# A change to a kernel

A Trainium2 kernel in Tile. Each change is traced through the code before it is run; then its result is given, and at the end why.

## The inputs

From the reference program:

~~~python
D_MODEL = 1024
BATCH = 1
SEQ = 512
DEPTH = 2
GRID_W = 64
CTX_LEN = 256
N_BRANCH = 4
BRANCH_W = D_MODEL // 2
CONV_W = 3
MLSTM_HEADS = 4
MLSTM_HD = BRANCH_W // MLSTM_HEADS
MLSTM_CHUNK = 64
POOL_WINDOWS = (2, 4, 8, 16)
POOL_GW = BRANCH_W // len(POOL_WINDOWS)
ATT_HEAD_DIM = 64
ATT_Q_HEADS = BRANCH_W // ATT_HEAD_DIM
ATT_KV_HEADS = 2
ATT_WINDOW = 128
ATT_BLOCK = 128
ROPE_BASE = 10000.0
SC_W = BRANCH_W
D_FF = 2816
EPS = 1e-6
SPLITS = (BRANCH_W, BRANCH_W, BRANCH_W, BRANCH_W, 4 * MLSTM_HEADS,
          BRANCH_W,
          ATT_Q_HEADS * ATT_HEAD_DIM, ATT_KV_HEADS * ATT_HEAD_DIM, ATT_KV_HEADS * ATT_HEAD_DIM,
          SC_W, SC_W, SC_W,
          N_BRANCH * D_MODEL)
IN_WIDTH = sum(SPLITS)
kernel_name = 'hybrid_mlstm_pool_swa_conv_diffusion_block'
_drawn_inputs = setup_inputs
def setup_inputs(seed: int = 0) -> dict:
    key = jax.random.key(seed)
    ks = jax.random.split(key, 20)
    D = D_MODEL
    nrm = lambda k, shape, s: jax.random.normal(k, shape, jnp.float32) * s
    x = nrm(ks[0], (BATCH, SEQ, D), 1.0)
    c = nrm(ks[1], (BATCH, D), 1.0)
    ctx = nrm(ks[2], (BATCH, CTX_LEN, D), 1.0)
    c_ctx = nrm(ks[3], (D,), 1.0)
    w_mod = nrm(ks[4], (DEPTH, D, 6 * D), 0.5 * D ** -0.5)
    b_mod = nrm(ks[5], (DEPTH, 6 * D), 0.01)
    norm_g = 1.0 + nrm(ks[6], (DEPTH, 4, D), 0.05)
    w_in = nrm(ks[7], (DEPTH, D, IN_WIDTH), D ** -0.5)
    mlstm_qk_conv = nrm(ks[8], (DEPTH, CONV_W, 2 * BRANCH_W), CONV_W ** -0.5)
    in_bias = nrm(ks[9], (DEPTH, 2, MLSTM_HEADS), 0.1)
    f_bias = jnp.linspace(3.0, 6.0, MLSTM_HEADS)[None, None] + nrm(ks[10], (DEPTH, 2, MLSTM_HEADS), 0.1)
    mlstm_gate_bias = jnp.concatenate([in_bias, f_bias], axis=1)
    pool_w = nrm(ks[11], (DEPTH, len(POOL_WINDOWS), POOL_GW, POOL_GW), POOL_GW ** -0.5)
    pool_scale = 1.0 + nrm(ks[12], (DEPTH, BRANCH_W), 0.05)
    attn_sink = nrm(ks[13], (DEPTH, ATT_Q_HEADS), 0.5)
    sconv_w = nrm(ks[14], (DEPTH, CONV_W, SC_W), CONV_W ** -0.5)
    w_branch = nrm(ks[15], (DEPTH, N_BRANCH, BRANCH_W, D), BRANCH_W ** -0.5)
    w_out = nrm(ks[16], (DEPTH, D, D), D ** -0.5)
    ffn_up = nrm(ks[17], (DEPTH, D, 2 * D_FF), D ** -0.5)
    ffn_conv = nrm(ks[18], (DEPTH, CONV_W, 2 * D_FF), CONV_W ** -0.5)
    ffn_down = nrm(ks[19], (DEPTH, D_FF, D), D_FF ** -0.5)
    return {'x': x, 'c': c, 'ctx': ctx, 'c_ctx': c_ctx, 'w_mod': w_mod, 'b_mod': b_mod, 'norm_g': norm_g,
            'w_in': w_in, 'mlstm_qk_conv': mlstm_qk_conv, 'mlstm_gate_bias': mlstm_gate_bias,
            'pool_w': pool_w, 'pool_scale': pool_scale, 'attn_sink': attn_sink, 'sconv_w': sconv_w,
            'w_branch': w_branch, 'w_out': w_out, 'ffn_up': ffn_up, 'ffn_conv': ffn_conv, 'ffn_down': ffn_down}
def setup_inputs(seed=0):
    import zlib
    import numpy as np
    out = dict(_drawn_inputs(seed))
    spreads = {}
    factors = {}
    for name, (base, spread) in spreads.items():
        noise = np.random.default_rng([zlib.crc32(name.encode()), seed]).standard_normal(out[name].shape)
        drawn = base * np.exp(spread * noise) if base else spread * noise
        out[name] = jnp.asarray(drawn.astype(out[name].dtype))
    for name, factor in factors.items():
        out[name] = (out[name] * factor).astype(out[name].dtype)
    return out
~~~

## The kernel

This version passes the check below. Parts that the changes do not touch are left out, as marked.

~~~python
import math
from itertools import cycle
from contextlib import ExitStack
import concourse.bass as bass
import concourse.tile as tile
from concourse import mybir
from concourse.bass import ds, ts
from concourse._compat import with_exitstack
F32 = mybir.dt.float32
F32R = mybir.dt.float32r
AF = mybir.ActivationFunctionType
ALU = mybir.AluOpType
AX = mybir.AxisListType
PSUM = bass.MemoryType.PSUM
P = 128
ARENA = 121 * 256
RATE_GATES = (1, 1.2)
RATE_MOD = 0.25
FIRST_GATES = (9, 18)
GATE_STOPS = (8, 16)
KV_CUT = (512, 256)
EDGES = (0, 4, 8, 12, 15, 18, 22)
DOWN_ROWS = 4
DOWN_AHEAD = 1
LAST_DOWN = 4
PLAIN = 3
RATE_MOD1 = 0.4
D = 1024
KC = 8
TX = 512
TC = 256
T = 768
NT = 6
HM = 4
DFF = 2816
NF = DFF // P
EPS = 1e-6
O_Q, O_K, O_V, O_O, O_G, O_P = 0, 512, 1024, 1536, 2048, 2064
# ... lines 39 to 41 left out
def block_kernel(
# ... lines 43 to 48 left out
    w_mod,
# ... lines 50 to 62 left out
    ffn_down,
# ... lines 64 to 69 left out
):
    nc = tc.nc
    PE, ACT, DVE, POOL = nc.tensor, nc.scalar, nc.vector, nc.gpsimd
    uid = [0]
    def nm(s):
        uid[0] += 1
        return f"{s}_{uid[0]}"
    def pool(name, side):
        return tc.alloc_tile_pool(name=nm(name), bufs=1, side=side)
    def t(p, shape, tag, dt=F32, bufs=1):
        return p.tile(shape, dt, tag=tag, name=nm(tag), bufs=bufs)
    class Arena:
        def __init__(self, base, words):
            self.base = base
            self.free = [[0, words, 0]]
            self.clock = 0
        def take(self, n, top=False):
            n = (n + 7) // 8 * 8
            if top:
# ... lines 89 to 91 left out
                off = f[0] + f[1]
                self.free = [f for f in self.free if f[1] > 0]
                return off, n
# ... lines 95 to 116 left out
            _, i, k = best
            off = self.free[i][0]
# ... lines 119 to 126 left out
    class Pool:
        def __init__(self, top=False):
            self.tags = {}
            self.top = top
        def tile(self, shape, dt, tag, name=None, bufs=1):
            n = math.prod(shape[1:])
            slots = self.tags.setdefault(tag, [])
            if len(slots) < bufs:
                s = arena.take(n, self.top)
            else:
                s = slots.pop(0)
                assert s[1] >= n, tag
            slots.append(s)
            return at(name, shape, dt, arena.base + 4 * s[0])
        def place(self, tag):
            return arena.base + 4 * self.tags[tag][-1][0]
        def release(self, *tags):
            for tg in tags or list(self.tags):
                for s in self.tags.pop(tg):
                    arena.give(*s)
# ... lines 147 to 149 left out
    base = nc.sbuf_base - 4 * words
    perm = pool("perm", "left")
    def at(name, shape, dt, off):
        return nc.alloc_sbuf_tensor_at(nm(name), shape, dt, offset=off).ap()
# ... lines 154 to 157 left out
    slots = {
        "raw": [ring + 4096 * i for i in range(RAW)],
        "wh": [ring + 4096 * (RAW + i) for i in range(WH)],
    }
    def slot(kind):
        s = slots[kind].pop(0)
        slots[kind].append(s)
        return s
    def more_slots(raw):
        for _ in range(raw):
            slots["raw"].append(arena.base + 4 * arena.take(1024)[0])
    class Lent:
        def __init__(self, **counts):
            self.got = []
            for kind, n in counts.items():
                for _ in range(n):
                    piece = arena.take(1024)
                    off = arena.base + 4 * piece[0]
                    slots[kind].insert(0, off)
                    self.got.append((kind, off, piece))
        def back(self):
            for kind, off, piece in self.got:
                slots[kind].remove(off)
                arena.give(*piece)
    cuts = []
    def psum(**tags):
        cuts.append((tags, tc.alloc_tile_pool(name=nm("psum"), bufs=1, space=PSUM)))
    psum(mm=2)
    psum(b2=1, b1=2)
# ... lines 187 to 193 left out
    def b1():
        return pst("b1", 512)
# ... lines 196 to 200 left out
    ident = t(perm, [P, P], "ident")
    nc.scalar.dma_start(ident, k_ident)
    mhalf = t(perm, [P, 1], "mhalf")
    POOL.memset(mhalf, -0.5)
    sel = t(perm, [P, 2, 2], "sel")
    POOL.memset(sel, 0.0)
    POOL.memset(sel[:, 0, 0:1], 1.0)
    POOL.memset(sel[:, 1, 1:2], 1.0)
    selr = t(perm, [P, 2, 2], "selr", F32R)
    ACT.copy(selr, sel)
    lnc = t(perm, [P, 1], "lnc")
    POOL.memset(lnc, -0.5 * math.log(P) - 2.0 * math.log(2.0))
    one = t(perm, [P, 1], "one")
    POOL.memset(one, 1.0)
    warm = t(perm, [P, 1], "warm")
    ACT.activation(warm, one, AF.Tanh)
    cps = b1()
    PE.transpose(cps[:, 0:16], crow, ident[0:16, 0:16])
    cc = t(perm, [P, 2, KC], "cc")
    DVE.tensor_copy(cc.rearrange("p v k -> p (v k)"), cps[:, 0:16])
    cth = t(perm, [P, 2, KC], "cth")
    ACT.activation(cth, cc, AF.Tanh, scale=0.5)
    DVE.scalar_tensor_tensor(cth, cth, 1.0, cc, op0=ALU.add, op1=ALU.mult)
    sc = t(perm, [P, KC, 2], "sc")
    DVE.tensor_scalar(sc.rearrange("p k v -> p v k"), cth, 0.5, None, op0=ALU.mult)
    gates_d = [tc.dram_tile([32, P, T if i == 0 else TX], F32, name=f"gates{i}") for i in range(2)]
    gdram = tc.dram_tile([2, 2, 2, D], F32, name="gdram")
# ... lines 228 to 239 stand in the diff
        raw = at("raw", [P, 1024], F32, off)
        nc.sync.dma_start(raw.rearrange("p (k c) -> p k c", k=k), src)
        return raw, off
    ahead = {}
    def wcols(l, w, col):
        if (l, col) in ahead and w.tensor.name == w_in.tensor.name:
            return ahead.pop((l, col))
        return split(load(w[:, col : col + P].rearrange("(k p) c -> p k c", p=P), KC))
    def umap(part, q):
        a, b = {0: (0, TX), 1: (TX, T), None: (0, T)}[part]
        return [(UL if q else UH)[:, k, a:b] for k in range(KC)]
# ... lines 251 to 256 left out
    def proj_steps(ps, wh, wl, uh, ul, n, off, sps, stops=(), parts=1):
        passes = []
        for c in range(parts):
            ks = range(c * n // parts, (c + 1) * n // parts)
            passes += [(wh, (uh, ul)[q], i) for i in ks for q in range(2)] + [(wl, uh, i) for i in ks]
        for pi, (w, u, i) in enumerate(passes):
            lw = w[:, off(i) : off(i) + P]
            s, e = pi == 0, pi == 3 * n - 1
            for part, c0, c1 in sps:
                o = TX * (part or 0)
                r = u[part][i][:, c0 - o : c1 - o]
                PE.matmul(ps[:, c0:c1], lhsT=lw, rhs=r, start=s, stop=e)
            if pi + 1 in stops:
                yield
    def proj(*args):
        for _ in proj_steps(*args):
            pass
    def fm_steps(wts, ps, sps, stops=(), parts=1):
        u = [{sp[0]: umap(sp[0], q) for sp in sps} for q in range(2)]
        return proj_steps(ps, *wts, u[0], u[1], KC, lambda i: i * P, sps, stops, parts)
    def fm(l, w, col, hc, place=mm):
        wts = wcols(l, w, col)
        ps = wide(place(), hc)
        for _ in fm_steps(wts, ps, even(hc)):
            pass
        return ps
    def fms(l, w, cols, cut, on, mid):
        wts = [wcols(l, w, col) for col, _ in cols]
        pss = [b2() if i == 2 else mm() for i in range(len(cols))]
        sps = spans(True, any(hc for _, hc in cols), cut)
        n = 0
        for i, sp in enumerate(sps):
            if i == len(sps) - 1:
                for _ in mid:
                    pass
            for wt, ps, (col, hc) in zip(wts, pss, cols):
                if sp[0] == 1 and not hc:
                    continue
                for _ in fm_steps(wt, ps, [sp], range(0, 24, 4), 2 if l == 0 and col < 4880 else 1):
# ... lines 296 to 299 left out
    def params(l, q):
        prow = perm.tile([P, P], F32, tag="prow", name=nm("prow"), bufs=1)
        q.dma_start(prow[0:48, :], b_mod[l].rearrange("(r q) -> r q", q=P))
        q.dma_start(prow[48:80, :], norm_g[l].rearrange("n (k q) -> (n k) q", q=P))
        q.dma_start(prow[80:104, :], qk_conv[l].rearrange("n (k q) -> (n k) q", q=P))
        q.dma_start(prow[104:116, :], sconv_w[l].rearrange("n (k q) -> (n k) q", q=P))
        q.dma_start(prow[116:120, :], pool_scale[l].rearrange("(k q) -> k q", q=P))
        ps = b1()
        PE.transpose(ps[:, 0:120], prow[0:120, :], ident[0:120, 0:120])
        pc = perm.tile([P, 120], F32, tag="pcol", name=nm("pcol"), bufs=2)
        DVE.tensor_copy(pc, ps[:, 0:120])
        sk = perm.tile([P, 8], F32, tag="sink", name=nm("sink"), bufs=2)
        q.dma_start(sk, attn_sink[l].partition_broadcast(P))
        return pc, sk
    def conv_params(l):
        fc = perm.tile([P, 132], F32, tag="fcol", name=nm("fcol"), bufs=2)
        fr = ffn_conv[l].rearrange("n (k q) -> (n k) q", q=P)
        for i in range(2):
            fro = perm.tile([66, P], F32, tag="prow", name=nm("frow"), bufs=1)
            nc.sync.dma_start(fro, fr[66 * i : 66 * (i + 1), :])
            ps = b1()
            PE.transpose(ps[:, 0:66], fro, ident[0:66, 0:66])
            DVE.tensor_copy(fc[:, 66 * i : 66 * (i + 1)], ps[:, 0:66])
        return fc
    pcs = {}
    halves = (slice(0, D // 2), slice(D // 2, D))
    mods = [perm.tile([P, 6, KC, 2], F32, tag="mod", name=nm("mod"), bufs=2) for _ in range(2)]
    def mod_finish(l, ch, row, md, ks=slice(0, KC)):
        pc = pcs[l][0]
        ps = b1()
        for k in range(KC)[ks]:
            PE.transpose(
                ps[:, 2 * k : 2 * k + 2],
                row[k // 4][0:2, (k % 4) * P : (k % 4 + 1) * P],
                ident[0:2, 0:2],
            )
        mc = mods[l][:, ch, ks]
        shape = [P, len(range(KC)[ks]), 2]
        DVE.tensor_tensor(
            mc,
            ps[:, 0:16].rearrange("p (k v) -> p k v", v=2)[:, ks],
            pc[:, ch * 8 : ch * 8 + 8][:, ks].unsqueeze(2).to_broadcast(shape),
            op=ALU.add,
        )
        if ch in (1, 4):
            g = pc[:, 48 + (0 if ch == 1 else 16) :][:, 0:8][:, ks]
            DVE.scalar_tensor_tensor(mc, mc, 1.0, g.unsqueeze(2).to_broadcast(shape), op0=ALU.add, op1=ALU.mult)
        elif ch in (2, 5):
            g = pc[:, 48 + (8 if ch == 2 else 24) :][:, 0:8]
            gc = md.tile([P, 2, KC], F32, tag="gc", name=nm("gc"), bufs=1)
            DVE.tensor_tensor(
                gc.rearrange("p v k -> p k v"), mc, g.unsqueeze(2).to_broadcast([P, KC, 2]), op=ALU.mult
            )
            ps2 = b1()
            PE.transpose(ps2[0:16, 0:P], gc.rearrange("p v k -> p (v k)"), ident)
            gr = md.tile([16, P], F32, tag="gr", name=nm("gr"), bufs=1)
            DVE.tensor_copy(gr, ps2[0:16, 0:P])
            nc.sync.dma_start(gdram[l, ch // 3].rearrange("v (k q) -> (v k) q", q=P), gr)
    def mod_dve(l, ch, md, bufs=2):
        vs = (0, 1) if (l == 0 or ch < 2) else (0,)
        row = []
        for hf in range(2):
            acc = {v: md.tile([P, 512], F32, tag=f"macc{v}", name=nm("macc"), bufs=1) for v in vs}
            for k2 in range(4):
                mr = md.tile([P, 2, 512], F32, tag="mraw", name=nm("mraw"), bufs=bufs)
                nc.sync.dma_start(
                    mr,
                    w_mod[l, k2 * 256 : (k2 + 1) * 256, ch * D + hf * 512 : ch * D + (hf + 1) * 512].rearrange(
                        "(k p) c -> p k c", p=P
                    ),
                )
                for kk in range(2):
                    k = 2 * k2 + kk
                    for v in vs:
                        if k == 0:
                            DVE.tensor_scalar(acc[v], mr[:, kk], sc[:, k, v : v + 1], None, op0=ALU.mult)
                        else:
                            DVE.scalar_tensor_tensor(
                                acc[v], mr[:, kk], sc[:, k, v : v + 1], acc[v], op0=ALU.mult, op1=ALU.add
                            )
                if k2 == 1:
                    yield
            ps = b1()
            hi = at("mh", [P, 2, 512], F32R, md.place("mraw"))
            for i, v in enumerate(vs):
                lo = at("ml", [P, 512], F32R, md.place(f"macc{v}"))
                ACT.copy(hi[:, v], acc[v])
                POOL.tensor_sub(lo, acc[v], hi[:, v].bitcast(F32))
                for m in (hi[:, v], lo):
                    PE.matmul(
                        ps[0:2, :],
                        lhsT=selr[:, v, :],
                        rhs=m,
                        start=i == 0 and m is not lo,
                        stop=i == len(vs) - 1 and m is lo,
                    )
            r = md.tile([2, 512], F32, tag="mrow", name=nm("mrow"), bufs=2)
            ACT.copy(r, ps[0:2, :])
            row.append(r)
            yield
        mod_finish(l, ch, row, md)
    def mod_load(tag, ch, hf, k2, md):
        mr = md.tile([P, 2, 512], F32, tag=tag, name=nm(tag), bufs=4)
        nc.sync.dma_start(
            mr,
            w_mod[0, k2 * 256 : (k2 + 1) * 256, ch * D + hf * 512 : ch * D + (hf + 1) * 512].rearrange(
                "(k p) c -> p k c", p=P
            ),
        )
        return mr
    def mod_row(ch, hf, ps, md):
        r = md.tile([2, 512], F32, tag=f"row{ch}", name=nm("mrow"), bufs=2)
        ACT.copy(r, ps[0:2, :])
        mod_finish(0, ch, {hf: r}, md, slice(4 * hf, 4 * hf + 4))
    def mod_first(ch, hf, md):
        acc = [md.tile([P, 512], F32, tag=f"macc{v}", name=nm("macc"), bufs=1) for v in range(2)]
        for k2 in range(4):
            mr = mod_load("mraw", ch, hf, k2, md)
            for kk in range(2):
                k = 2 * k2 + kk
                for v in range(2):
                    if k == 0:
                        DVE.tensor_scalar(acc[v], mr[:, kk], sc[:, k, v : v + 1], None, op0=ALU.mult)
                    else:
                        DVE.scalar_tensor_tensor(
                            acc[v], mr[:, kk], sc[:, k, v : v + 1], acc[v], op0=ALU.mult, op1=ALU.add
                        )
            yield
        ps = b1()
        for v in range(2):
            PE.matmul(ps[0:2, :], lhsT=sel[:, v, :], rhs=acc[v], start=v == 0, stop=v == 1)
        mod_row(ch, hf, ps, md)
        yield
    def mod_pe(ch, hf, md):
        ps = b1()
        for k2 in range(4):
            mr = mod_load("praw", ch, hf, k2, md)
            for kk in range(2):
                k = 2 * k2 + kk
                PE.matmul(ps[0:2, :], lhsT=sc[:, k, :], rhs=mr[:, kk], start=k == 0, stop=k == KC - 1)
            yield
        mod_row(ch, hf, ps, md)
    def square(np_, ss, src):
        sq = np_.tile([P, D // 2], F32, tag="sq", name=nm("sq"), bufs=2)
        ACT.activation(sq, src, AF.Square, scale=D**-0.5, accum_out=ss)
    def rstd(s0, s1):
        ms = small("ms", 1, 6)
        POOL.tensor_scalar(ms, s0, s1, EPS, op0=ALU.add, op1=ALU.add)
        r = small("rs", 1, 6)
        POOL.tensor_tensor(r, ms, mhalf, op=ALU.pow)
        return r
    def to_u(np_, l, which, j0, xns, ks=range(KC), inplace=None):
# ... lines 452 to 454 left out
        a, b = mods[l][:, 3 * which + 1], mods[l][:, 3 * which]
        for k in ks:
            ps = b1()
            for i, xn in enumerate(xns):
                PE.transpose(ps[:, i * P : (i + 1) * P], xn[:, k * P : (k + 1) * P], ident)
            src, uh, ul = ps[:, 0:n], UH[:, k, o : o + n], UL[:, k, o : o + n]
            if inplace is None:
# ... lines 462 to 469 left out
    def gains(np_, l, which, hc):
        gs = []
        for part in range(2 if hc else 1):
            g = np_.tile([P, D], F32, tag=f"gt{part}", name=nm("gt"), bufs=1)
# ... lines 474 to 504 left out
    def gate_prep(l, gp, cols):
# ... lines 506 to 520 left out
        ps = mm()
# ... lines 522 to 533 left out
        def row(tag, n=T):
# ... lines 535 to 545 left out
        DVE.scalar_tensor_tensor(lf, lf, 0.0, t1, op0=ALU.min, op1=ALU.subtract)
        m = row("m")
        DVE.tensor_tensor_scan(m, lf, ig, 0.0, op0=ALU.add, op1=ALU.max)
# ... lines 549 to 552 left out
        DVE.tensor_tensor_scan(b, keep, lf, 0.0, op0=ALU.mult, op1=ALU.add)
# ... lines 554 to 557 left out
        mp = row("mp", NT)
# ... lines 559 to 573 left out
        DVE.tensor_tensor(v3(t2), v3(rr), mp.unsqueeze(2).to_broadcast([R, NT, P]), op=ALU.add)
# ... lines 575 to 590 left out
        ps = mm()
# ... lines 592 to 607 left out
    def attention(l, ap, pools, kept, ys, pc, sk, mid):
# ... lines 609 to 642 left out
        for jq in range(4):
# ... lines 644 to 653 left out
            for i in range(6 if hc else 4):
# ... lines 655 to 698 left out
                def finish(i=i, jq=jq, g=g, kts=kts, pt=pt):
# ... lines 700 to 711 left out
                    for k0 in range(0, len(kts), 2):
                        kk = kts[k0 : k0 + 2]
# ... lines 714 to 731 left out
                    lo = bp.tile([64, 256], F32, tag="avl", name=nm("avl"), bufs=1)
# ... lines 733 to 745 left out
    def mlstm_head(l, h, cols, pc, ml, ct, hml):
# ... lines 747 to 749 left out
        def conv_silu(col, f, tag, c):
            w = T if c else TX
            ps = fm(l, w_in[l], col, c)
            cv = ct.tile([P, T], F32, tag="ct", name=nm("cv"), bufs=2)
# ... lines 754 to 761 left out
        k2 = conv_silu(O_K + h * P, 4 + h, "k2", True)
        ps = fm(l, w_in[l], O_V + h * P, True)
# ... lines 764 to 785 left out
        for d in range(2):
# ... lines 787 to 792 left out
            POOL.affine_select(
# ... lines 794 to 798 left out
                base=0,
# ... lines 800 to 877 left out
        ps = fm(l, w_in[l], O_O + h * P, hc)
# ... lines 879 to 890 left out
    def put_ys(ys, f, src, hc):
        for part, (a, b) in enumerate(((0, TX), (TX, T))):
            if part == 1 and not hc:
                continue
            h, lo = ys[part][0][f], ys[part][1][f]
# ... lines 896 to 914 left out
    def merge(l, nb, ys, acc, ct, first, kept, last=False):
# ... lines 916 to 944 left out
    def sconv_branch(l, ys, pc, ct):
        hc = l == 0
        n = T if hc else TX
        for f in range(4):
            pss = []
            for o in (O_S10, O_S11, O_S9):
                ps = fm(l, w_in[l], o + f * P, hc)
                if o == O_S10:
                    z = ct.tile([P, T], F32, tag="pd", name=nm("z"))
                    ACT.copy(z[:, 0:n], ps[:, 0:n])
                elif o == O_S11:
                    DVE.tensor_mul(z[:, 0:n], ps[:, 0:n], z[:, 0:n])
                    cv = ct.tile([P, T], F32, tag="sa", name=nm("zc"))
                    dwconv(cv, z, [pc[:, 104 + 4 * i + f :][:, 0:1] for i in range(3)], hc)
                else:
                    DVE.tensor_mul(cv[:, 0:n], ps[:, 0:n], cv[:, 0:n])
                    put_ys(ys, f, cv, hc)
                yield
    def pool_branch(l, ys, pc, ct):
# ... lines 964 to 966 left out
        for g in range(4):
            ps = fm(l, w_in[l], O_P + g * P, hc)
            pd = ct.tile([P, WD], F32, tag="pd", name=nm("pd"))
            POOL.memset(pd[:, 0:16], 0.0)
            POOL.memset(pd[:, 528:544], 0.0)
            ACT.copy(pd[:, 16:528], ps[:, 0:TX])
            if hc:
                POOL.memset(pd[:, 800:816], 0.0)
                ACT.copy(pd[:, 544:800], ps[:, TX:T])
# ... lines 976 to 989 left out
            def ending(g=g, iv=iv):
# ... lines 991 to 993 left out
                for i, w in ((0, TX), (TX, TC)) if hc else ((0, TX),):
                    py = b1()
                    PE.matmul(py[:, 0:w], lhsT=pw, rhs=iv[:, i : i + w], start=True, stop=True)
                    ACT.activation(yb[:, i : i + w], py[:, 0:w], AF.Copy, scale=pc[:, 116 + g : 117 + g])
# ... lines 998 to 1004 left out
    def run(*gens):
        live = [[g, r, 0.0] for g, r in gens]
        while live:
            for g in list(live):
                g[2] += g[1]
                while g[2] >= 1:
                    g[2] -= 1
                    try:
                        next(g[0])
                    except StopIteration:
                        live.remove(g)
                        break
# ... lines 1017 to 1034 stand in the diff
            ACT.copy(h, src)
            POOL.tensor_sub(lo, src, h.bitcast(F32))
            return h, lo
        def prepare(f):
            r1, o1 = load(ffn_up[0][:, f * P : (f + 1) * P].rearrange("(k p) c -> p k c", p=P), KC)
            r2, o2 = load(ffn_up[0][:, DFF + f * P : DFF + (f + 1) * P].rearrange("(k p) c -> p k c", p=P), KC)
            os12, os34 = slot("raw"), slot("raw")
            s12 = at("s12", [P, 1024], F32, os12)
            s34 = at("s34", [P, 1024], F32, os34)
            lo, hi = slice(0, 512), slice(512, 1024)
            DVE.tensor_add(s12[:, lo], r2[:, lo], r2[:, hi])
            DVE.tensor_sub(s12[:, hi], s12[:, lo], r1[:, lo])
            POOL.tensor_sub(s34[:, lo], r1[:, lo], r2[:, lo])
            POOL.tensor_sub(s34[:, hi], r1[:, hi], s12[:, hi])
            got = part(r1, o1), part(s12, os12), part(s34, os34)
            h, l_ = (at(n, [P, 512], F32R, o) for n, o in (("wh", o2), ("wl", o2 + 2048)))
            ACT.copy(h, r2[:, hi])
            POOL.tensor_sub(l_, r2[:, hi], h.bitcast(F32))
# ... lines 1053 to 1055 left out
        np_.release()
        conv_act(0, pss[0], pss[1])
        tp = Pool()
        B = {
            "11": (UH[:, 0:4, 0:HT], UL[:, 0:4, 0:HT]),
            "21": (UH[:, 4:8, 0:HT], UL[:, 4:8, 0:HT]),
            "22": (UH[:, 4:8, HT:T], UL[:, 4:8, HT:T]),
# ... lines 1063 to 1065 left out
        for i in range(4):
            ths.append(t(tp, [P, 4, HT], f"th{i}", F32R))
            tf = t(tp, [P, 4, HT], f"tl{i}")
            tfs.append(tf)
            tls.append(at("tl", [P, 4, HT], F32R, tp.place(f"tl{i}")))
        for j in range(3):
            sl = slice(j * P, (j + 1) * P)
# ... lines 1073 to 1077 left out
        for i in (1, 0, 2, 3):
            ACT.copy(ths[i], tfs[i])
            (DVE, POOL)[i % 2].tensor_sub(tls[i], tfs[i], ths[i].bitcast(F32))
            B[f"T{i + 1}"] = (ths[i], tls[i])
        yb.release()
        lent, more = Lent(raw=5, wh=4), Lent(raw=2, wh=2)
        for f in range(1, PLAIN):
            while len(pss) < 2 * f + 2:
                pss.append(fm(0, ffn_up[0], cols[len(pss)], True))
            conv_act(f, pss[2 * f], pss[2 * f + 1])
        ready = [prepare(PLAIN)]
        cuts.pop()[1].release()
        psum(v=2)
        def product(ps, w, o, b, start, stop):
            passes = [(0, q, k) for k in range(4) for q in range(2)] + [(1, 0, k) for k in range(4)]
            for i, (r, q, k) in enumerate(passes):
                PE.matmul(
                    ps,
                    lhsT=w[r][:, o + k * P : o + (k + 1) * P],
                    rhs=B[b][q][:, k],
                    start=start and i == 0,
                    stop=stop and i == 11,
                    skip_group_check=True,
                )
        pend = []
        def pair(f, weights):
            w1, w12, w34, w22 = weights
            g, v = wide(mm(), True), wide(pst("v", 1024), True)
            g0, g1, v0, v1 = (z[:, h : h + HT] for z in (g, v) for h in (0, HT))
            p1, u1, u2 = (fp.tile([P, HT], F32, tag=tg, name=nm(tg), bufs=n) for tg, n in (("p1", 2), ("u1", 2), ("u2", 1)))
            product(v0, w1, 0, "11", True, True)
            ACT.copy(p1, v0)
            if pend:
                pend.pop()()
            product(g0, w1, 512, "21", True, True)
            product(v0, w12, 512, "T2", False, True)
            ACT.copy(u1, v0)
            product(g1, w12, 0, "T1", True, True)
            product(v0, w34, 0, "T3", False, True)
            ACT.copy(u2, v0)
            DVE.tensor_add(v1, g1, u2)
            def rest():
                product(v0, w22, 0, "T4", False, True)
                product(g1, w34, 512, "22", False, True)
                DVE.tensor_add(g0, g0, p1)
                DVE.tensor_add(g1, g1, u1)
                conv_act(f, g, v)
            pend.append(rest)
        for f in range(PLAIN, NF):
            if f + 1 < NF:
                ready.append(prepare(f + 1))
            pair(f, ready.pop(0))
        pend.pop()()
        tp.release()
        fp.release()
        more.back()
        cuts.pop()[1].release()
        psum(b2=1, b1=2)
        np_ = Pool()
# ... lines 1137 to 1153 stand in the diff
                    PE.matmul(
                        ps[:, h],
                        lhsT=a[q][:, i * P : (i + 1) * P],
                        rhs=w[r][:, h],
                        start=pi == 0 and f == 0,
                        stop=pi == 2 and f == NF - 1,
                    )
        def finish(j, ps):
            v = yb.tile([P, D], F32, tag="y", name=nm("y"), bufs=4)
# ... lines 1163 to 1169 stand in the diff
            for s in range(2):
                pss = [mm(), mm(), b2()]
                begin, last = (LAST_DOWN, NF) if s == 0 else (1, NF - LAST_DOWN)
                fs = [(f, *factors(s, f)) for f in range(begin)]
                for i in range(3):
                    for f, w, a in fs:
                        down(pss[i], f, w, a, i)
                for f in range(begin, last):
                    yield
                    w, a = factors(s, f)
                    for i in range(3):
                        down(pss[i], f, w, a, i)
                        if f > 9:
                            next(u, None)
                yield
                if s == 0:
                    done = [finish(j, pss[j]) for j in range(3)]
                    u = to_u(np_, 1, 0, 0, done[0:2])
                else:
                    list(u)
                    fs = [(f, *factors(s, f)) for f in range(last, NF)]
                    for i in range(3):
                        for f, w, a in fs:
                            down(pss[i], f, w, a, i)
                        if i == 2:
                            list(u)
                        done.append(finish(3 + i, pss[i]))
                        if i == 0:
                            u = to_u(np_, 1, 0, 2, done[2:4])
                        elif i == 2:
                            u = to_u(np_, 1, 0, 4, done[4:6])
                    state["late"] = u
        run((sweeps(), 1), (seq(*[mod_dve(1, ch, mp) for ch in (1, 0)]), 0.35))
        mp.release()
        lent.back()
        wr.release()
        np_.release("gt0", "gt1", "xr", "sq")
        def ending(late):
            yield from late
            np_.release()
            yb.release()
        return ending(state["late"])
    def make_rows():
        def rows(wr, w, k, bufs, eng=POOL):
            raw, _ = load(w[k * P : (k + 1) * P, :].unsqueeze(1), 1)
            h = wr.tile([P, 1024], F32R, tag="wrh", name=nm("wrh"), bufs=bufs)
            lo = wr.tile([P, 1024], F32R, tag="wrl", name=nm("wrl"), bufs=bufs)
            ACT.copy(h, raw)
            eng.tensor_sub(lo, raw, h.bitcast(F32))
            return h, lo
# ... lines 1220 to 1224 left out
    n0 = Pool()
    xts = []
    def load_x(j):
        xt = n0.tile([P, D], F32, tag="x0" if j < 4 else "x1", name=nm("x0"), bufs=4)
        xts.append(xt)
        if j < 4:
            nc.sync.dma_start(xt, xsrc(0, j))
    def first(j):
        xt = xts[j]
        sq = n0.tile([P, D], F32, tag="sq", name=nm("sq"), bufs=1)
        ss = small("ss", 2, 8)
        ACT.activation(sq, xt, AF.Square, scale=D**-0.5, accum_out=ss[:, 0:1])
# ... lines 1237 to 1239 left out
        else:
            DVE.tensor_scalar(xt, xt, r, None, op0=ALU.mult)
# ... lines 1242 to 1250 left out
    pcs[0] = params(0, nc.scalar)
    for hf in range(2):
        run((mod_first(1, hf, n0), 1), (mod_pe(0, hf, n0), 1), (firsts() if hf == 0 else iter(()), 1))
        list(to_u(n0, 0, 0, 0, xts[0:4], range(4 * hf, 4 * hf + 4)))
    n0.release(*[tg for tg in n0.tags if tg not in ("x1", "sq", "tt")])
    def late():
# ... lines 1257 to 1259 left out
        for j in (4, 5):
            first(j)
            yield
        yield from to_u(n0, 0, 0, 4, xts[4:6])
        n0.release()
    late = late()
    rotm = t(perm, [P, P], "rotm")
    nc.sync.dma_start(rotm, k_rot)
    for l in range(2):
        if l == 1:
            more_slots(raw=1)
        hc = l == 0
        njs = NT if hc else 4
        n = T if hc else TX
        pc, sk = pcs[l]
        yp = Pool(l == 0)
        cols = t(yp, [P, 2, 324], "cols")
        ys = new_ys(yp, hc)
        ap = Pool()
        kept = att_prep(l, ap)
        gp = Pool()
        prep = gate_prep(l, gp, cols)
        pools = []
        att = attention(l, ap, pools, kept, ys, pc, sk, late)
# ... lines 1284 to 1287 left out
        gp.release()
        bp = Pool()
        pools.append(bp)
        side = [(gates, RATE_GATES[l])]
        if l == 0:
            side.append((seq(*[mod_dve(0, ch, bp) for ch in (2, 4, 3, 5)]), RATE_MOD))
        run((att, 1), *side)
        bp.release()
        ap.release()
        mg = Pool()
        acc = [t(mg, [P, n], f"acc{f}") for f in range(8)]
# ... lines 1299 to 1301 left out
        ml = Pool()
        def fills():
            yield from merge(l, 2, ys, acc, mg, True, True)
            y2 = new_ys(yp, hc)
            yield from sconv_branch(l, y2, pc, mg)
            yield from merge(l, 3, y2, acc, mg, False, True)
            y3 = new_ys(yp, hc)
            yield from pool_branch(l, y3, pc, mg)
            yield from merge(l, 1, y3, acc, mg, False, False)
        mp = Pool()
        y4 = {}
        def heads():
            for h in range(4):
                yield from mlstm_head(l, h, cols, pc, ml, mg, hml)
            ml.release()
            y4.update(new_ys(mp, hc))
            for f in range(4):
# ... lines 1319 to 1325 stand in the diff
        mg.release("ct", "pd", "sa", "sb", "pw", *[f"hml{f}" for f in range(4)])
        wr = Pool()
        rows = make_rows()
        fc = conv_params(l)
        ws = []
        if not hc:
            UH, UL = (at("U1", [P, KC, TX], F32R, base + 4 * KC * TX * i) for i in range(2))
            arena.give(-(RAW + WH) * 1024 - 2 * KC * TC, 2 * KC * TC)
        for k, _ in enumerate(merge(l, 0, y4, acc, mg, False, True, True)):
            if k < 6:
                ws.append(rows(wr, w_out[l], k, KC, DVE))
        mg.release("th")
        mp.release()
        ws += [rows(wr, w_out[l], k, KC) for k in range(len(ws), KC)]
        mg.release()
        yb = Pool()
        if hc:
            Y = t(yb, [P, NT * D], "Y").rearrange("p (j d) -> p j d", j=NT)
            y = [Y[:, j] for j in range(NT)]
        else:
            y = [t(yb, [P, D], f"y{j}") for j in range(njs)]
        np_ = Pool()
        gs = gains(np_, l, 0, hc)
        late = iter(())
        for j in range(njs):
            ps = mm() if j % 3 < 2 else b2()
            for k in range(KC):
                for pi, (m_, q) in enumerate(((UH, 0), (UH, 1), (UL, 0))):
                    for h in halves:
                        PE.matmul(
# ... lines 1356 to 1359 left out
                            stop=pi == 2 and k == KC - 1,
                        )
            if j % 2 == 0:
                list(late)
            residual(np_, gs, j, ps, xsrc(l, j), y[j], x1d[j * P : (j + 1) * P, :], False)
            if j % 2:
                late = to_u(np_, l, 1, j - 1, y[j - 1 : j + 1], inplace=Y if hc else None)
        wr.release()
        wr = Pool()
        fp = Pool()
        if hc:
# ... lines 1371 to 1377 stand in the diff
            cv = []
            cols = [q * DFF + f * P for q in range(2)]
            if f == 0:
                cols = [(col, hc) for col in cols + [P]]
                pss.extend(fms(l, ffn_up[l], cols, 256, 3 if hc else 0, late))
                np_.release()
            for q in range(2):
                ps = pss.pop(0) if pss else fm(l, ffn_up[l], cols[q], hc, lambda: next(ring)())
                cvt = fp.tile([P, T], F32, tag="cv", name=nm("fcv"), bufs=3)
                dwconv(cvt, ps, [fc[:, 44 * i + 22 * q + f :][:, 0:1] for i in range(3)], hc)
                cv.append(cvt)
            ACT.activation(cv[0][:, 0:n], cv[0][:, 0:n], AF.Silu)
            DVE.tensor_mul(cv[1][:, 0:n], cv[0][:, 0:n], cv[1][:, 0:n])
            ah = wr.tile([P, n], F32R, tag="ah", name=nm("ah"), bufs=5)
            al = wr.tile([P, n], F32R, tag="al", name=nm("al"), bufs=5)
            ACT.copy(ah, cv[1][:, 0:n])
            DVE.tensor_sub(al, cv[1][:, 0:n], ah.bitcast(F32))
            return ah, al
        def down(av, ws, j, ps, i0, i1, hs=(halves,)):
            for hh in hs:
                for i in range(i0, i1):
                    for pi, (q, r) in enumerate(((0, 0), (0, 1), (1, 0))):
                        for h in hh:
                            PE.matmul(
# ... lines 1402 to 1407 left out
        def ffn():
            edges = EDGES
            pairs = [up_pair(0)]
            for g in range(len(edges) - 1):
                lo, hi = edges[g], edges[g + 1]
                while len(pairs) < hi:
                    pairs.append(up_pair(len(pairs)))
                    yield
                ws = [rows(wr, ffn_down[l], f, DOWN_ROWS) for f in range(lo, hi)]
                if hi < NF:
                    pairs.append(up_pair(hi))
                    yield
                if hi == NF:
                    break
                for j in range(njs):
                    ps = next(ring)()
                    down(pairs[lo:hi], ws, j, ps, 0, hi - lo)
                    if g == 0:
                        ACT.copy(y[j], ps)
                    else:
# ... lines 1428 to 1434 stand in the diff
        gs = gains(np_, l, 1, hc)
        late = iter(())
        pss = []
        for j in range(DOWN_AHEAD):
            pss.append(next(ring)())
            down(av, ws, j, pss[j], 0, len(av) - 1)
        for j in range(njs):
# ... lines 1442 to 1444 left out
            else:
                pss.append(next(ring)())
# ... lines 1447 to 1449 left out
            for h in halves if end else [slice(0, D)]:
                DVE.tensor_add(y[j][:, h], pss[j][:, h], y[j][:, h])
            residual(np_, gs, j, y[j], x1d[j * P : (j + 1) * P, :], y[j], out[0, j * P : (j + 1) * P, :], True)
        np_.release()
        yb.release()
        wr.release()
    while cuts:
        cuts.pop()[1].release()
    perm.release()
_INS = [
# ... lines 1460 to 1463 left out
    "w_mod",
# ... lines 1465 to 1477 left out
    "ffn_down",
]
_OUTS = [((1, 512, 1024), "float32")]
def _constants():
    import numpy as np
    f = np.float32
    ident = np.eye(P, dtype=f)
# ... lines 1485 to 1507 left out
def kernel(**inputs):
# ... lines 1509 to 1516 left out
    for name, a in src:
        a = _np.ascontiguousarray(a)
        arrays[name] = a
        args.append(nc.dram_tensor(name, a.shape, _mybir.dt.from_np(a.dtype), kind="ExternalInput").ap())
    for i, (shape, dtype) in enumerate(_OUTS):
        dt = _mybir.dt.from_np(_np.dtype(dtype))
        args.append(nc.dram_tensor(f"out_{i}_dram", shape, dt, kind="ExternalOutput").ap())
# ... lines 1524 to 1528 left out
~~~

## The check

Each version is built for the chip and then run in the instruction-level simulator with its race detector on. The run must end, and the outputs must be finite and agree with the reference within bounds. A version can fail by a data race, a semaphore race, a deadlock, NaN or inf, wrong values, a read of memory that it has not written, or a refusal by the build. The simulator fills memory that was never written with NaN and refuses most reads of bytes that still belong to an earlier tile. Tile gives a tile its slot at its first write; tiles of one tag take their slots in the order in which the code first writes them, while other ready work may be reordered; a deadlock over slots is found when the kernel is built. The race detector takes semaphore waits and drains, with what follows from them, as order. Queue order serves between TensorE's matmuls and transposes, except in the row-tile case below; on another engine it does not order a compute instruction's write after an earlier compute instruction's read, whatever the distance. It also counts as data races, when nothing orders them, two engines on one PSUM bank and 32-partition quadrant, reads included; two matmuls from different row tiles of one tiling mode into one bank and quadrant; and two Pool instructions in which different Q7 cores both read or both write the same 16 partitions, the cores being counted from each operand's start partition. A wait on an engine's compute instruction covers its earlier compute instructions. Most reads of SBUF or PSUM bytes last written under another tensor's name are refused, padding included.

## Change 1, to the kernel above

~~~diff
--- before.py
+++ after.py
@@ -228,12 +228,12 @@
     x1d = tc.dram_tile([T, D], F32, name="x1d")
     x2d = tc.dram_tile([T, D], F32, name="x2d")
     rows_d = [tc.dram_tile([8, 1544], F32, name=f"rows{i}") for i in range(2)]
-    def split(raw):
+    def split(raw, eng=POOL):
         raw, off = raw
         h = at("wh", [P, 1024], F32R, slot("wh"))
         lo = at("wl", [P, 1024], F32R, off)
         ACT.copy(h, raw)
-        POOL.tensor_sub(lo, raw, h.bitcast(F32))
+        eng.tensor_sub(lo, raw, h.bitcast(F32))
         return h, lo
     def load(src, k):
         off = slot("raw")
@@ -1017,18 +1017,24 @@
     def seq(*gens):
         for g in gens:
             yield from g
-    a_d = tc.dram_tile([NF, P, T], F32, name="a_d")
+    a_d = tc.dram_tile([NF, 2, P, T], F32, name="a_d")
     HT = T // 2
     def fast_ffn(fc, Y, late, yb, np_, wr, fp):
         mp = Pool()
         def conv_act(f, g, v):
-            cv = fp.tile([P, T], F32, tag="cv", name=nm("cv"), bufs=2)
+            cv = fp.tile([P, T], F32, tag="cv", name=nm("cv"), bufs=1)
             dwconv(cv, v, [fc[:, 44 * i + 22 + f :][:, 0:1] for i in range(3)], True)
             cg = fp.tile([P, T], F32, tag="cg", name=nm("cg"), bufs=1)
             dwconv(cg, g, [fc[:, 44 * i + f :][:, 0:1] for i in range(3)], True)
-            ACT.activation(g[:, 0:T], cg, AF.Silu)
-            DVE.tensor_mul(cv, g[:, 0:T], cv)
-            nc.sync.dma_start(a_d[f], cv)
+            g = g[:, 0:T]
+            ACT.activation(g, cg, AF.Silu)
+            DVE.tensor_mul(g, g, cv)
+            ah = fp.tile([P, T], F32R, tag="ah", name=nm("ah"), bufs=1)
+            ACT.copy(ah, g)
+            al = fp.tile([P, T], F32R, tag="al", name=nm("al"), bufs=1)
+            DVE.tensor_sub(al, g, ah.bitcast(F32))
+            nc.sync.dma_start(a_d[f, 0], ah.bitcast(F32))
+            nc.sync.dma_start(a_d[f, 1], al.bitcast(F32))
         def part(src, off):
             h = at("wh", [P, 1024], F32R, slot("wh"))
             lo = at("wl", [P, 1024], F32R, off)
@@ -1137,17 +1143,12 @@
         yb = Pool()
         gs = gains(np_, 0, 1, True)
         def factors(s, f):
-            w = split(load(ffn_down[0][f * P : (f + 1) * P, :].unsqueeze(1), 1))
-            if s == 0 and f < 2:
-                af, ah, al = (at(n, [P, HT], d, spare.pop()) for n, d in (("af", F32), ("ah", F32R), ("al", F32R)))
-            else:
-                af = wr.tile([P, HT], F32, tag="af", name=nm("af"), bufs=3)
-                ah = wr.tile([P, HT], F32R, tag="ah", name=nm("ah"), bufs=5)
-                al = wr.tile([P, HT], F32R, tag="al", name=nm("al"), bufs=5)
-            nc.sync.dma_start(af, a_d[f, :, s * HT : (s + 1) * HT])
-            ACT.copy(ah, af)
-            (DVE, POOL)[f % 2].tensor_sub(al, af, ah.bitcast(F32))
-            return w, (ah, al)
+            w = split(load(ffn_down[0][f * P : (f + 1) * P, :].unsqueeze(1), 1), (POOL, DVE)[f % 2])
+            a = []
+            for q in range(2):
+                a.append(wr.tile([P, HT], F32R, tag=f"a{q}", name=nm("a"), bufs=6))
+                nc.sync.dma_start(a[q].bitcast(F32), a_d[f, q, :, s * HT : (s + 1) * HT])
+            return w, a
         def down(ps, f, w, a, i):
             for pi, (q, r) in enumerate(((0, 0), (0, 1), (1, 0))):
                 for h in halves:
@@ -1163,7 +1164,6 @@
             residual(np_, gs, j, ps, x1d[j * P : (j + 1) * P, :], v, x2d[j * P : (j + 1) * P, :], False)
             return v
         state = {}
-        spare = [base + 4 * (i * T + HT) for i in (*range(4), KC, KC + 1)]
         def sweeps():
             done = []
             u = iter(())
@@ -1319,7 +1319,7 @@
                 put_ys(y4, f, hml[f], hc)
                 yield
         dp = Pool()
-        mods1 = seq(*[mod_dve(1, ch, dp, 1) for ch in (2, 4, 3, 5)]) if l == 1 else iter(())
+        mods1 = seq(*[mod_dve(1, ch, dp, 1) for ch in (2, 4, 3)]) if l == 1 else iter(())
         run((heads(), 1), (fills(), 1), (mods1, RATE_MOD1))
         dp.release()
         yp.release()
@@ -1371,7 +1371,7 @@
             pcs[1] = params(1, nc.sync)
             late = fast_ffn(fc, Y, late, yb, np_, wr, fp)
             continue
-        more_slots(raw=4)
+        more_slots(raw=2)
         ring = cycle((mm, mm, b2))
         pss = []
         def up_pair(f):
@@ -1428,7 +1428,7 @@
                         DVE.tensor_add(y[j], ps, y[j])
                 yield
             ffn.last = (pairs[lo:hi], ws)
-        run((ffn(), 1))
+        run((ffn(), 1), (mod_dve(1, 5, fp), 0.25))
         fp.release()
         np_ = Pool()
         av, ws = ffn.last
~~~

### Trace

1. The hunks, in diff order.
 - `split` gains `eng=POOL`.
 - `a_d` becomes `[NF, 2, P, T]`.
 - `conv_act`: tag `cv` drops to one buffer; the product goes back into PSUM `g`; new `fp` tags `ah`, `al` (F32R, T words); two DMAs out.
 - `factors`: weight split alternates POOL/DVE; tags `a0`, `a1` (HT words, bufs 6) are filled by DMA through `bitcast(F32)`; `af`, `ah`, `al` and `spare` go.
 - `mods1` loses channel 5.
 - `more_slots(raw=4)` becomes 2.
 - `run` in layer 1 gains `mod_dve(1, 5, fp)` at 0.25.

2. `split`. `lo` lies at `off`, the bytes of `raw`. `eng.tensor_sub(lo, raw, h.bitcast(F32))` is in place with equal start and step. On DVE this is a two-input fp32 op. The Trainium skill's VectorE page gives `tensor_tensor` no 2-port mode, so the split-halves overlap hazard does not arise. The ACT read of `raw` precedes the write because the subtraction reads `h`. Both inputs start at partition 0, so no cross-quadrant hang. `wcols` passes one argument and keeps POOL. Closed.

3. `conv_act`, operands. `ACT.activation(g, cg, AF.Silu)` writes fp32 PSUM, as before. `DVE.tensor_mul(g, g, cv)` has one PSUM input and one SBUF input, with 4-byte PSUM output. `ACT.copy(ah, g)` reads PSUM. `DVE.tensor_sub(al, g, ah.bitcast(F32))` has again one PSUM input. The Trainium skill's PSUM page limits VectorE to one PSUM tensor input; both DVE lines keep to it. GpSimd gets no PSUM operand.

4. `conv_act`, order on the banks of `g`. Activation, mul, copy and sub form a chain: mul reads what ACT wrote, copy reads what mul wrote, sub reads `ah`. So ACT and DVE never touch the bank together. TensorE comes back to that `mm` buffer two pairs later, under a new tile that waits for the release, which depends on all accessors, the subtraction included. For f = 3 the closure `rest` runs `conv_act` after both accumulating products; pair 4 takes the other `mm` buffer. `dwconv` reads `g` before the activation overwrites it, through `cg`. Closed.

5. Single buffers `cv`, `ah`, `al`. For f = 1, `ah` is a new tensor at the bytes that the f = 0 DMA reads. The write must wait on that DMA; the access history covers that as it did for the rotating `cv`, which a DMA also read. After `dwconv`, `cv` is now read only by the mul. There is no cycle: the DMA depends only on earlier work. Cost is time only.

6. Space in the fast phase, in words. th/tl: 8 × 4 × 384 = 12288. Lent slots: (5+4+2+2) × 1024 = 13312. p1, u1, u2: 5 × 384 = 1920. Tags cv, cg, ah, al: 4 × 768 = 3072. Sum 30592 against `ARENA` 30976 (if `words` for the arena is that constant; its line is left out), so 384 words spare; before, 1152. `np_` is released before `conv_act(0, ...)`, and `yb` before the lending.
 Fragmentation: once `Y` (6144) has gone, 30976 − 12288 − 3072 = 15616 words are free, and thirteen pieces of 1024 leave 2304 for five of 384. The placement rule of `take` is left out, so whether holes align cannot be settled. The total fits; a residual risk stays.

7. `a_d` indices. Write `a_d[f, 0]` is `[P, T]` from `[P, T]`; read `a_d[f, q, :, s*HT:(s+1)*HT]` is `[P, HT]`. f runs 0..21 in both. Sweep 0 reads columns 0..383, sweep 1 reads 384..767. Every read plane has been written: f = 0 by the first `conv_act`, f = 1, 2 by the plain loop, 3..21 by `pair`, the last through `pend.pop()()`. The DRAM tile is tracked, so loads wait for stores.

8. DMA dtypes. The Trainium skill's DMA page says a float32r destination always casts, and a cast needs GpSimd. Here both sides are F32, the SBUF tiles through `bitcast(F32)`, so the sync queue gets a plain copy. Is the data a proper F32R operand? `ah` and `al` are written by engine instructions with an F32R output, and the copy keeps bits. `down` reads `a[q]` as F32R with `lhsT` of 128 columns against F32R weights, same dtype. Would the builder demand that the direct writer of an F32R operand be typed F32R? The kernel does make `selr` by `ACT.copy(selr, sel)` from exact values 0 and 1, which leaves that question open; the Trainium skill does not say. The name is the same tensor on write and read, so no foreign-name read.

9. Rotation of `a0`/`a1`. Sweep 0: `fs` holds f = 0..3, four live of six. f = 4, 5 take slots 5, 6; f = 6 takes slot 1, whose readers `down(pss[i], 0, ...)` were issued before. Middle, f = 12: slot 1 again, last user f = 6, done in program order. Sweep 1 ends with f = 18..21 held, four of six. Space is 12 × 384 = 4608 against 13 × 384 = 4992. The returned list `a` indexes as the tuple did: a[0] high, a[1] low. `spare` has no remaining user in the printed lines, and its removal needs nothing written.

10. Channel 5 moved. Who needs it? `gains(np_, l, 1, hc)` after `run`, reading `gdram[1, 1]` (its lines are left out; `mod_finish` writes `gdram[l, ch // 3]` = `[1, 1]`). `to_u` uses only channels 3·which and 3·which+1: 0, 1, 3, 4, and 3 and 4 stay in `mods1`, 2 stays for the mixer gain. `run` loops until every generator ends, so the gdram write is traced before `gains`.
 Trips: `ffn` yields 5+5+5+4+4+3 = 26 times; `mod_dve` needs five nexts, at rate 0.25 reached at turn 20. It completes before `fp.release()`.

11. `mod_dve(1, 5, fp)` inside. `vs` is (0,). `hi` `[P, 2, 512]` lies on the last `mraw`; only `hi[:, 0]` is written and read. `lo` lies on `macc0`; its subtraction is in place on POOL. The next half's `macc0` is a new tensor written first by k == 0. The matmul has start for `hi`, stop for `lo`. `b1()` tiles are used and dropped before the next `b1()`; the transposes of `late` inside `up_pair(0)` run before the first mod step. `sc`, `selr` and `pcs[1]` live in `perm`. No slot cycle.

12. Space in layer 1 ffn, words: y 4096, ah/al 10 × 512 = 5120, cv 3 × 768 = 2304, rows 8 × 1024 = 8192, added raw slots 3 × 1024, and mod: 512 + 2048 + 1024 + 16 + 128 = 3728. Sum 26512 against 30976 + 4096 given back. `np_` exists only during `up_pair(0)`, before mod tiles are taken. Fits.
 With two raw slots fewer, `load` rotates sooner; `split`'s `lo` sits in a raw slot until its matmuls are done. `fms` holds three at once, and the ring has RAW + 1 + 2 of them; nothing in `up_pair` or `down` keeps more, since `rows` copies to its own tiles.

13. Values. The high/low split is the same arithmetic as before, done before the store rather than after the load; the mul reads silu from PSUM as before. Channel 5 is computed by the same code.

14. Weighing. No race, hang or wrong value follows. Two residual risks, both build refusals: the 384-word slack in step 6 and the F32R operand loaded by a DMA typed F32 in step 8. The riskiest new access is that load; `nc.sync.dma_start(a[q].bitcast(F32), a_d[f, q, ...])` copies bits that `ACT.copy(ah, g)` and the subtraction already produced as F32R. The forecast is a pass.

Verdict before the run: it passes the check (chance of passing: 71 in 100).

### Result

The version passed the check. It also gave the right result on a Trainium2 chip.

## Why change 1 passed

A near version read memory that it had not written, or went out of bounds:

~~~text
RuntimeError: Attempt to read data for sbuf tensor wl_1248_4374 (id: 667) accessed memory that's potentially conflicting with
  - macc_1250_4403 (line 153, id: 668)
~~~

From that version to this one (the hunks that bear on the fault; 11 others are left out):

~~~diff
--- before.py
+++ after.py
@@ -399,65 +399,4 @@
             yield
         mod_finish(l, ch, row, md)
-    def mod_ring(l, jobs):
-        off = slots["raw"].pop()
-        pc = pcs[l][0]
-        for ch, v in jobs:
-            for hf in range(2):
-                ks = slice(4 * hf, 4 * hf + 4)
-                acc = at("macc", [P, 512], F32, off)
-                for k2 in range(4):
-                    raw, _ = load(
-                        w_mod[l, k2 * 256 : (k2 + 1) * 256, ch * D + hf * 512 : ch * D + (hf + 1) * 512].rearrange(
-                            "(k p) c -> p k c", p=P
-                        ),
-                        2,
-                    )
-                    for kk in range(2):
-                        k = 2 * k2 + kk
-                        w = raw[:, kk * 512 : (kk + 1) * 512]
-                        if k == 0:
-                            DVE.tensor_scalar(acc, w, sc[:, k, v : v + 1], None, op0=ALU.mult)
-                        else:
-                            DVE.scalar_tensor_tensor(acc, w, sc[:, k, v : v + 1], acc, op0=ALU.mult, op1=ALU.add)
-                    if k2 == 1:
-                        yield
-                yield
-                hi = at("mh", [P, 512], F32R, slot("raw"))
-                lo = at("ml", [P, 512], F32R, off)
-                ACT.copy(hi, acc)
-                POOL.tensor_sub(lo, acc, hi.bitcast(F32))
-                ps = b1()
-                for m in (hi, lo):
-                    PE.matmul(ps[0:2, :], lhsT=selr[:, 0, :], rhs=m, start=m is hi, stop=m is lo)
-                row = at("mrow", [2, 512], F32, off + 2048)
-                ACT.copy(row, ps[0:2, :])
-                yield
-                ps = b1()
-                for k in range(4):
-                    PE.transpose(ps[:, 2 * k : 2 * k + 2], row[:, k * P : (k + 1) * P], ident[0:2, 0:2])
-                mc = mods[l][:, ch, ks, v : v + 1]
-                DVE.tensor_tensor(
-                    mc,
-                    ps[:, 0:8].rearrange("p (k v) -> p k v", v=2)[:, :, 0:1],
-                    pc[:, ch * 8 : ch * 8 + 8][:, ks].unsqueeze(2),
-                    op=ALU.add,
-                )
-                if ch in (1, 4):
-                    g = pc[:, 48 + (0 if ch == 1 else 16) :][:, 0:8][:, ks].unsqueeze(2)
-                    DVE.scalar_tensor_tensor(mc, mc, 1.0, g, op0=ALU.add, op1=ALU.mult)
-            if ch in (2, 5):
-                gc = at("gc", [P, KC], F32, off)
-                DVE.tensor_tensor(
-                    gc.unsqueeze(2),
-                    mods[l][:, ch, :, v : v + 1],
-                    pc[:, 48 + (8 if ch == 2 else 24) :][:, 0:8].unsqueeze(2),
-                    op=ALU.mult,
-                )
-                ps = b1()
-                PE.transpose(ps[0:KC, 0:P], gc, ident)
-                gr = at("gr", [KC, P], F32, off + 2048)
-                DVE.tensor_copy(gr, ps[0:KC, 0:P])
-                nc.sync.dma_start(gdram[l, ch // 3, v].rearrange("(k q) -> k q", q=P), gr)
-        slots["raw"].append(off)
     def mod_load(tag, ch, hf, k2, md):
         mr = md.tile([P, 2, 512], F32, tag=tag, name=nm(tag), bufs=4)
@@ -1378,8 +1319,8 @@
                 put_ys(y4, f, hml[f], hc)
                 yield
-        if l == 0:
-            pcs[1] = params(1, nc.sync)
-        mods1 = mod_ring(1, ((1, 0), (1, 1), (0, 0), (0, 1), (2, 0), (4, 0), (3, 0), (5, 0))) if l == 0 else iter(())
+        dp = Pool()
+        mods1 = seq(*[mod_dve(1, ch, dp, 1) for ch in (2, 4, 3)]) if l == 1 else iter(())
         run((heads(), 1), (fills(), 1), (mods1, RATE_MOD1))
+        dp.release()
         yp.release()
         mg.release("ct", "pd", "sa", "sb", "pw", *[f"hml{f}" for f in range(4)])
~~~

The easiest place to break was new modulation work interleaved with weights held across a `yield`. Here channel 5 runs as `mod_dve(1, 5, fp)`, and its accumulator comes from `md.tile([P, 512], F32, tag=f"macc{v}", ...)`. That is arena space of its own, not a slot of the weight ring. `dp = Pool()` does the same for channels 2, 4 and 3.

The near version ran `mod_ring`, which began with `off = slots["raw"].pop()`. Since `slot` takes index 0 and appends it again, `pop()` removes the slot handed out last. `split` puts `lo` ("wl") on exactly those bytes, and a suspended consumer had matmuls still to issue. `at("macc", [P, 512], F32, off)` then claimed them. The message names this overlap: a read of `wl_1248_4374` against `macc_1250_4403`. The close name counters make the slot just handed out the likely one; which projection or merge held it is not shown. The rule comes from the message and the check: for most reads, bytes must still belong to the tensor being read.

In `factors`, `a[q]` is an F32R tile filled by a plain copy of bits rounded by `ACT.copy(ah, g)` and `DVE.tensor_sub(al, ...)`. The build accepted it, and the chip result was right.

The trace in hindsight. Step 11, with the space sum of step 12, decided it: the moved channel has private `macc0`, `mraw` and `mrow` tiles, and its accumulator overlays no held weight. Step 7 closed the new DRAM planes, step 9 the six-deep rotation. Recounted: 30592 words in step 6, 26 yields in step 10, 26512 words in step 12; all agree. Step 6 rested on the omitted placement rule and arena size, step 10 partly on the omitted body of `gains`. The result settles two open doubts for this build: the arena could place the pieces, and an F32R matmul operand loaded from the DRAM tile `a_d` by a DMA typed F32 is accepted.

To carry over. When side work is interleaved with generators that hold ring slots across a `yield`, check where its accumulator lives: popping the end of a ring that appends on use takes the newest slot, whose weights may still have to be read.
